# A change to a kernel

A Trainium2 kernel in raw Bass. Each change is traced through the code before it is run; then its result is given, and at the end why.

## The inputs

From the reference program:

~~~python
D_MODEL = 2048
BATCH = 1
SEQ = 256
DEPTH = 1
N_HEADS = 16
Q_LORA_RANK = 512
KV_LORA_RANK = 512
QK_NOPE_DIM = 128
QK_ROPE_DIM = 64
V_HEAD_DIM = 128
ROPE_THETA = 10000.0
ATTN_WIDTH = N_HEADS * V_HEAD_DIM
Q_BLOCK = 128
POOL_WIDTH = D_MODEL // 2
POOL_WINDOWS = (2, 4, 8, 16)
POOL_GROUPS = len(POOL_WINDOWS)
POOL_GROUP_DIM = POOL_WIDTH // POOL_GROUPS
N_MEM = 256
MEM_HEADS = 4
MEM_HEAD_DIM = D_MODEL // MEM_HEADS
D_FF = 5632
CONV_WIDTH = 3
EPS = 1e-6
IN_SIZES = (Q_LORA_RANK, KV_LORA_RANK, QK_ROPE_DIM, POOL_WIDTH, D_MODEL, D_MODEL)
D_IN = Q_LORA_RANK + KV_LORA_RANK + QK_ROPE_DIM + POOL_WIDTH + 2 * D_MODEL
kernel_name = "hybrid_mla_pool_memxattn_convffn"
_drawn_inputs = setup_inputs
def setup_inputs(seed: int = 0) -> dict:
    key = jax.random.key(seed)
    ks = iter(jax.random.split(key, 40))
    L = DEPTH
    def w(shape, fan_in):
        return jax.random.normal(next(ks), shape, jnp.float32) * fan_in ** -0.5
    def gain(shape):
        return 1.0 + 0.05 * jax.random.normal(next(ks), shape, jnp.float32)
    x = jax.random.normal(next(ks), (BATCH, SEQ, D_MODEL), jnp.float32)
    mem = jax.random.normal(next(ks), (BATCH, N_MEM, D_MODEL), jnp.float32)
    offset = jax.random.randint(next(ks), (BATCH, 1), 0, 4096, jnp.int32)
    positions = (offset + jnp.arange(SEQ, dtype=jnp.int32)[None, :]).astype(jnp.int32)
    return {
        "x": x,
        "mem": mem,
        "positions": positions,
        "g_mix_pre": gain((L, D_MODEL)),
        "w_in": w((L, D_MODEL, D_IN), D_MODEL),
        "g_q_a": gain((L, Q_LORA_RANK)),
        "w_q_b": w((L, Q_LORA_RANK, N_HEADS * (QK_NOPE_DIM + QK_ROPE_DIM)), Q_LORA_RANK),
        "g_kv_a": gain((L, KV_LORA_RANK)),
        "w_kv_b": w((L, KV_LORA_RANK, N_HEADS * (QK_NOPE_DIM + V_HEAD_DIM)), KV_LORA_RANK),
        "w_attn_br": w((L, ATTN_WIDTH, D_MODEL), ATTN_WIDTH),
        "w_pool_grp": w((L, POOL_GROUPS, POOL_GROUP_DIM, POOL_GROUP_DIM), POOL_GROUP_DIM),
        "pool_scale": gain((L, POOL_WIDTH)),
        "w_pool_br": w((L, POOL_WIDTH, D_MODEL), POOL_WIDTH),
        "w_mix_out": w((L, D_MODEL, D_MODEL), D_MODEL),
        "g_mix_post": gain((L, D_MODEL)),
        "g_mem_pre": gain((L, D_MODEL)),
        "g_mem_kv": gain((L, D_MODEL)),
        "w_mem_q": w((L, D_MODEL, D_MODEL), D_MODEL),
        "w_mem_kv": w((L, D_MODEL, 2 * D_MODEL), D_MODEL),
        "w_mem_o": w((L, D_MODEL, D_MODEL), D_MODEL),
        "g_mem_post": gain((L, D_MODEL)),
        "g_ffn_pre": gain((L, D_MODEL)),
        "w_ffn_in": w((L, D_MODEL, 2 * D_FF), D_MODEL),
        "conv_w": w((L, CONV_WIDTH, 2 * D_FF), CONV_WIDTH),
        "conv_b": 0.01 * jax.random.normal(next(ks), (L, 2 * D_FF), jnp.float32),
        "w_ffn_out": w((L, D_FF, D_MODEL), D_FF),
        "g_ffn_post": gain((L, D_MODEL)),
    }
def setup_inputs(seed=0):
    import zlib
    import numpy as np
    out = dict(_drawn_inputs(seed))
    spreads = {}
    factors = {'g_q_a': 7.245, 'g_kv_a': 4.976, 'conv_b': 7.934, 'pool_scale': 7.794}
    for name, (base, spread) in spreads.items():
        noise = np.random.default_rng([zlib.crc32(name.encode()), seed]).standard_normal(out[name].shape)
        drawn = base * np.exp(spread * noise) if base else spread * noise
        out[name] = __import__('jax').numpy.asarray(drawn.astype(out[name].dtype))
    for name, factor in factors.items():
        out[name] = (out[name] * factor).astype(out[name].dtype)
    return out
~~~

## The kernel

This version passes the check below. Parts that the changes do not touch are left out, as marked.

~~~python
from contextlib import ExitStack
import numpy as np
import concourse.bass as bass
from concourse import mybir
ALU = mybir.AluOpType
ACT = mybir.ActivationFunctionType
AX = mybir.AxisListType
F32 = mybir.dt.float32
F32R = mybir.dt.float32r
I32 = mybir.dt.int32
P = 128
NEG = -1.0e30
# ... lines 13 to 21 left out
def hybrid_layer(nc, a, out, x3_spill):
    S, D = a["x"].shape[1:]
    TT = S // P
    KD = D // P
    QL = a["w_q_b"].shape[1]
    KL = QL // P
    NH = 16
    NOPE, ROPE, VD = 128, 64, 128
    HALF = ROPE // 2
    PW = a["w_pool_br"].shape[1]
    KP = PW // P
    DFF = a["w_ffn_out"].shape[1]
    KF = DFF // P
    NC = 512
    ND = D // NC
    NF = DFF // NC
# ... lines 38 to 40 left out
    MSCALE = float(MHD ** -0.5)
    V_LAT = 0
    V_POOLIN = V_LAT + 2 * KD // 2
    V_KPE = V_POOLIN + 2 * KD // 2
    V_GRP = V_KPE + 4
    V_YP = V_GRP + 4
# ... lines 47 to 50 left out
    V_MQ = V_MKV + 2 * ND * 8
    V_MO = V_MQ + ND * 8
    V_FIN = V_MO + ND * 8
    V_FOUT = V_FIN + 2 * NF * 8
    N_UNITS = V_FOUT + ND * 24
    U_LAT, U_POOLIN, U_KPE, U_YP, U_ATT = 0, 2, 4, 5, 9
# ... lines 57 to 59 left out
    U_MQ = U_MKV + 2 * ND
    U_MO = U_MQ + ND
    U_FIN = U_MO + ND
    U_FOUT = U_FIN + 2 * NF
    T_X, T_Q, T_C, T_D, T_Y, T_O = 0, 8, 10, 12, 16, 20
# ... lines 65 to 67 left out
    T_MOUT = T_X2 + 8
    T_X3 = T_MOUT + 8
    A_SET, A_KPE, A_PAIR = 0, 2, 3
# ... lines 71 to 79 stand in the diff
    w_grp = a["w_pool_grp"][0].rearrange("g (c p) d -> p (g c) d", p=P)
    C_Q, C_C, C_PE, C_U = 0, QL, 2 * QL, 2 * QL + ROPE
    C_GA, C_GP = C_U + PW, C_U + PW + D
    tok = a["x"][0].rearrange("(t p) d -> p t d", p=P)
    memtok = a["mem"][0].rearrange("(t p) d -> p t d", p=P)
    outtok = out[0].rearrange("(t p) d -> p t d", p=P)
    ctx = ExitStack()
    def sb(scope, name, shape, dt=F32):
        return scope.enter_context(nc.sbuf_tensor(name, shape, dt))
    def sem(name):
        return ctx.enter_context(nc.semaphore(name))
    raw = sb(ctx, "raw", [P, RAW_SLOTS, 2, 2 * NC])
# ... lines 92 to 99 stand in the diff
    std = sb(ctx, "std", [P, 9, TT])
    rstd = sb(ctx, "rstd", [P, 9, TT])
    life_a = ExitStack()
    actA = sb(life_a, "actA", [P, 2, KD, S], F32R)
    mixmem = ExitStack()
    actB = sb(mixmem, "actB", [P, 2, KD, S], F32R)
    bufX = sb(mixmem, "bufX", [P, TT, D])
    bufY = sb(mixmem, "bufY", [P, TT, D])
# ... lines 108 to 111 left out
    sinT = sb(mix, "sinT", [P, TT, HALF])
    kpeT = sb(mix, "kpeT", [ROPE, S])
# ... lines 114 to 119 stand in the diff
    pm0 = sb(early, "pm0", [P, 4, S])
    pm1 = sb(early, "pm1", [P, 4, P])
    pos_i = sb(early, "pos_i", [P, TT], I32)
# ... lines 123 to 157 left out
    life_a.close()
    tail = ExitStack()
# ... lines 160 to 165 stand in the diff
    mv_sb = bufY[:, :, NC:2 * NC]
    mp_sb = bufY[:, :, 2 * NC:2 * NC + S]
    mpT = bufY[:, :, 3 * NC:3 * NC + S]
    mqT = kch[:, :, :].rearrange("p t n -> p (t n)").rearrange("p (d s) -> p d s", s=S)
    bank = [ctx.enter_context(nc.psum_tensor(f"bank{i}", [P, 512], F32)) for i in range(8)]
    acc = bank[0:2]
# ... lines 172 to 185 stand in the diff
        "sq_done", "sum_done", "var_done", "std_done", "rstd_done"))
    rope_step, trig_ok, abs_ok, rope_ok, ang_ok = (sem(n) for n in (
        "rope_step", "trig_ok", "abs_ok", "rope_ok", "ang_ok"))
    s_filled, s_max, s_nmax, s_exp, s_rsum, s_norm = (sem(n) for n in (
        "s_filled", "s_max", "s_nmax", "s_exp", "s_rsum", "s_norm"))
    mp_ok = sem("mp_ok")
    mrg_mul, mrg_ok = sem("mrg_mul"), sem("mrg_ok")
    mem_in, x_again, gpost_in = sem("mem_in"), sem("x_again"), sem("gpost_in")
    y_gained, res_done = sem("y_gained"), sem("res_done")
    mv_ok, m_filled, m_max, m_nmax, m_exp, m_rsum, m_norm = (sem(n) for n in (
        "mv_ok", "m_filled", "m_max", "m_nmax", "m_exp", "m_rsum", "m_norm"))
    mpT_filled, mpT_out = sem("mpT_filled"), sem("mpT_out")
    spill, x3_in, stored = sem("spill"), sem("x3_in"), sem("stored")
    ga_filled, ua_filled, conv_step, gconv, uconv, gelu_ok, f_mul, f_hi, f_lo = (sem(n) for n in (
# ... lines 200 to 212 left out
    SQ = {}
    count = 0
    for n, parts in ((N_X, 8), (N_Q, 2), (N_C, 2), (N_MEM, 8), (N_Y1, 8), (N_X2, 8), (N_Y2, 8), (N_X3, 8), (N_Y3, 8)):
        SQ[n] = count
# ... lines 217 to 219 left out
    def _(sp):
        def load(c, cs, src, n, kts=4):
            s = cs % RAW_SLOTS
            if not (isinstance(c, int) and c < RAW_SLOTS):
                sp.wait_ge(lo_done, 2 * c - 2 * RAW_SLOTS + 2)
            if n == NC:
                dst = raw[:, s, :, :].rearrange("p u (k n) -> p (u k) n", n=n)[:, 0:kts, :]
                sp.dma_start(dst, src).then_inc(w_loaded[s], 32)
            else:
                per = kts // 2
# ... lines 230 to 247 stand in the diff
            load(V_KPE // 2 + j, j, w_in[:, 8 * j:8 * j + 8, C_PE:C_PE + ROPE], ROPE, 8)
        for j in range(2):
# ... lines 250 to 337 left out
    def _(pe):
        def unit(v, vs, lhs, kts, n, u, first, last):
            s = vs % AHEAD
            pe.wait_ge(lo_done, v + 1)
            for t in range(TT):
                if first and not (isinstance(u, int) and u == 0):
                    pe.wait_ge(acc_out[t], u)
                for kk, k in enumerate(kts):
                    hi, lo = lhs(0, k)[:, t * P:(t + 1) * P], lhs(1, k)[:, t * P:(t + 1) * P]
                    wh, wl = whi[:, s, kk * n:(kk + 1) * n], wlo[:, s, kk * n:(kk + 1) * n]
                    f, l = first and kk == 0, last and kk == len(kts) - 1
                    pe.matmul(acc[t][:, 0:n], hi, wh, start=f, stop=False)
                    pe.matmul(acc[t][:, 0:n], hi, wl, start=False, stop=False)
                    mm = pe.matmul(acc[t][:, 0:n], lo, wh, start=False, stop=l)
                if last and t == 0:
                    mm.then_inc(acc0_ready, 1)
            mm.then_inc(w_used, 1)
        def lhsA(part_, k):
            return actA[:, part_, k, :]
        def lhsB(part_, k):
            return actB[:, part_, k, :]
# ... lines 359 to 393 stand in the diff
                t_fill(T_Q + (v - 10) // 2, (v - 10) // 2, zlat[:, 0, :, :], v - 10)
        for v in range(16):
            unit(V_POOLIN + v, v, lhsA, (2 * (v % 8), 2 * (v % 8) + 1), NC, U_POOLIN + v // 8, v % 8 == 0, v % 8 == 7)
            if v in (2, 4):
                pe.wait_ge(acc_out[0], U_LAT + 2)
                pe.wait_ge(acc_out[1], U_LAT + 2)
                t_fill(T_C + (v - 2) // 2, (v - 2) // 2, zlat[:, 1, :, :], v - 2)
        def pooled(f):
            t_wait(T_D + f)
            for j in range(2):
# ... lines 404 to 406 left out
                mm = pe.matmul(tr[f % 2][:, o + P:o + S], bufY[:, 1, k * P:(k + 1) * P], pm1[:, f, :],
                               start=False, stop=True)
            mm.then_inc(t_filled, 1)
        pe.wait_ge(pm_ok, 8)
        for v in range(4):
            unit(V_KPE + v, v, lhsA, range(4 * v, 4 * v + 4), ROPE, U_KPE, v == 0, v == 3)
            if v == 0:
                for t in range(TT):
                    pe.wait_ge(acc_out[t], U_POOLIN + 2)
# ... lines 416 to 418 left out
                pooled(2)
                pooled(3)
# ... lines 421 to 430 stand in the diff
                    dh, dl = lhsB(0, 2 * g + c), lhsB(1, 2 * g + c)
                    pe.matmul(dst, wh, dh, start=(c == 0), stop=False)
# ... lines 433 to 448 stand in the diff
                pair, fs = 2 * i + m, A_PAIR + 5 * m
                for k in range(12):
# ... lines 451 to 457 left out
                    if k in (5, 6):
                        h = k - 5
                        for t in range(TT):
                            pe.wait_ge(acc_out[t], u + 2)
# ... lines 462 to 506 left out
        def column(v, u, lhs, job):
            for k in range(8):
                unit(v + k, k, lhs, (2 * k, 2 * k + 1), NC, u, k == 0, k == 7)
                job(k)
# ... lines 511 to 619 left out
        def a_fill(m, i, banks, done):
            for t in range(TT):
                pe.wait_ge(acc_out[t], U_FIN + 2 * i + m + 1)
            if m == 1 or not isinstance(i, int) or i > 0:
                pe.wait_ge(gconv, 2 * i + 2 * m)
            for b in range(2):
                for j in range(2):
                    for t in range(TT):
                        mm = pe.transpose(banks[b][:, j * S + t * P:j * S + (t + 1) * P],
                                          a_sb[:, m, t, (2 * b + j) * P:(2 * b + j + 1) * P], ident[:, :])
                mm.then_inc(done, 1)
# ... lines 631 to 650 stand in the diff
        def lhsG(h, k):
# ... lines 652 to 667 left out
    def _(act):
        def hi(v, vs):
            if isinstance(v, int) and v >= N_UNITS:
                return
            c = (vs // 2) % RAW_SLOTS
            turn = v // 8 if isinstance(v, int) else None
            act.wait_ge(w_loaded[c], 32 * (turn + 1))
            if v >= AHEAD:
                act.wait_ge(w_used, v - AHEAD + 1)
            w = width(v)
            act.activation(whi[:, vs % AHEAD, 0:w], raw[:, c, vs % 2, 0:w], ACT.Copy).then_inc(hi_done, 1)
# ... lines 679 to 690 left out
        def evac(u, v, dst, n=None, width=NC, func=ACT.Copy):
            if n is not None:
                act.wait_ge(rstd_done, n + 1)
            for t in range(TT):
                if t == 0:
                    act.wait_ge(acc0_ready, u + 1)
                else:
                    act.wait_ge(w_used, v + 1)
                scale = 1.0 if n is None else rstd[:, n, t:t + 1]
                act.activation(dst[t], acc[t][:, 0:width], func, scale=scale).then_inc(acc_out[t], 1)
        def square(n, k, src, dst=None):
            j, t = k // 2, k % 2
            if SQ[n] + k > 0:
                act.wait_ge(sq_done, SQ[n] + k)
            act.activation(sc[0][:, :], src, ACT.Square,
                           accum_out=part[:, n, t, j:j + 1] if dst is None else dst).then_inc(sq_done, 1)
# ... lines 707 to 749 stand in the diff
            if k % 8 == 7:
                for t in range(TT):
# ... lines 752 to 760 stand in the diff
            if k % 8 == 7:
                evac(U_POOLIN + k // 8, V_POOLIN + k,
# ... lines 763 to 766 left out
            if k in (2, 4):
                f = (k - 2) // 2
                t_split(T_C + f, f, [lat[:, 0, KL + 2 * f + j, :] for j in range(2)], G_KV + 2 * f)
# ... lines 770 to 784 stand in the diff
                    if k == 3:
# ... lines 786 to 791 stand in the diff
                pair, fs = 2 * i + m, A_PAIR + 5 * m
                for k in range(12):
# ... lines 794 to 809 left out
                    if k in (8, 9):
                        h = k - 8
                        act.wait_ge(s_nmax, 2 * pair + h + 1)
                        for t in range(TT):
                            pr = prob[:, h, t * P:(2 * t + 1) * P]
                            act.activation(pr, pr, ACT.Exp, bias=nmax[:, h, t:t + 1], scale=SCALE,
                                           accum_out=ssum[:, h, t:t + 1]).then_inc(s_exp, 1)
# ... lines 817 to 820 left out
        def merged(n):
            def job(k):
                if k in (2, 3):
                    t_split(T_MRG + 2 * n + k - 2, k - 2, [actA[:, 0, 4 * n + 2 * (k - 2) + j, :] for j in range(2)])
# ... lines 825 to 840 stand in the diff
            return [buf[:, t, bass.ds(n * NC, NC)] for t in range(TT)]
# ... lines 842 to 844 left out
        act.wait_ge(t_out, T_O + 8)
# ... lines 846 to 857 left out
        column(V_MIX, U_MIX, 0, chunk(bufY, 0), None, mem_squares, y=N_Y1)
# ... lines 859 to 864 left out
        column(V_MIX, U_MIX, 1, chunk(bufY, 1), None, mem_split, y=N_Y1)
# ... lines 866 to 891 left out
        def mem_head(n):
            def job(k):
# ... lines 894 to 896 left out
                if k == 2:
                    act.wait_ge(m_nmax, n + 1)
                    for t in range(TT):
                        act.activation(mp_sb[:, t, :], sc[0][:, t * S:(t + 1) * S], ACT.Exp, bias=mnmax[:, t:t + 1],
                                       scale=MSCALE, accum_out=msum[:, t:t + 1]).then_inc(m_exp, 1)
# ... lines 902 to 912 left out
        def last_head(k):
            if k == 5:
# ... lines 915 to 917 left out
                act.dma_start(gpost, a["g_mem_post"].broadcast_to([P, D])).then_inc(gpost_in, 16)
# ... lines 919 to 952 stand in the diff
            ffn_turn(i, False)
# ... lines 954 to 960 stand in the diff
                    act.wait_ge(w_used, V_FOUT)
                    act.dma_start(x3[:, :, :], x3_spill.rearrange("(t p) d -> p t d", p=P)).then_inc(x3_in, 16)
                if first and k in (3, 5):
                    up_hi(NF - 1, k // 4)
# ... lines 965 to 976 stand in the diff
        fout(ND - 1, False)
        root(N_Y3)
    @block.vector
    def _(dve):
        def lo(v, vs):
            c, w = (vs // 2) % RAW_SLOTS, width(vs)
            dve.wait_ge(hi_done, v + 1)
            dve.tensor_tensor(wlo[:, vs % AHEAD, 0:w], raw[:, c, vs % 2, 0:w], f32(whi[:, vs % AHEAD, 0:w]),
                              ALU.subtract).then_inc(lo_done, 1)
        def lo_at(base, i, per, k):
            v = base + k + AHEAD + i * per
# ... lines 988 to 1001 stand in the diff
            return [[buf[:, h, k + j, :] for j in range(2)] for h in range(2)]
        def norm(n, parts, width=D):
            dve.wait_ge(sq_done, SQ[n] + parts)
            dve.tensor_reduce(ssq[:, n, :], part[:, n, :, :], AX.X, ALU.add).then_inc(sum_done, 1)
            dve.wait_ge(sum_done, n + 1)
            dve.tensor_scalar(var[:, n, :], ssq[:, n, :], 1.0 / width, EPS, ALU.mult, ALU.add).then_inc(var_done, 1)
            dve.wait_ge(std_done, n + 1)
            dve.reciprocal(rstd[:, n, :], std[:, n, :]).then_inc(rstd_done, 1)
        steps = [0]
        def step(op):
            op.then_inc(rope_step, 1)
            steps[0] += 1
            dve.wait_ge(rope_step, steps[0])
        def rotate(xs, first_step, rotations):
            if not isinstance(rotations, int):
                dve.wait_ge(rope_ok, rotations)
            for h, x in enumerate(xs):
                x1, x2 = x[:, :, 0:HALF], x[:, :, HALF:ROPE]
                dve.tensor_tensor(rope_part(h, 0), x1, cosT[:, :, :], ALU.mult)
                dve.tensor_tensor(rope_part(h, 1), x2, sinT[:, :, :], ALU.mult)
                dve.tensor_tensor(rope_part(h, 2), x2, cosT[:, :, :], ALU.mult)
                last = dve.tensor_tensor(rope_part(h, 3), x1, sinT[:, :, :], ALU.mult)
            last.then_inc(rope_step, 1)
            dve.wait_ge(rope_step, first_step + 1)
            for h, x in enumerate(xs):
                dve.tensor_tensor(x[:, :, 0:HALF], rope_part(h, 0), rope_part(h, 1), ALU.subtract)
                last = dve.tensor_tensor(x[:, :, HALF:ROPE], rope_part(h, 2), rope_part(h, 3), ALU.add)
            last.then_inc(rope_ok, 1)
        def rope_part(h, j):
# ... lines 1031 to 1044 stand in the diff
                for t in range(TT):
                    step(dve.tensor_scalar(ang[:, t, :], invf[:, :], posf[:, t:t + 1], None, ALU.mult))
# ... lines 1047 to 1050 left out
                                                  in1=ang[:, :, :], op0=ALU.mult, op1=ALU.add))
                step(dve.tensor_scalar(ang[:, :, :], ang[:, :, :], 3.1415925, -3.1415925, ALU.min, ALU.max))
# ... lines 1053 to 1063 stand in the diff
            if k == 0:
                norm(N_C, 2, QL)
# ... lines 1066 to 1083 stand in the diff
        dve.wait_ge(consts_ok, 3)
        with dve.Fori(0, NH // 4) as i:
            for m in range(2):
                u, pair = U_ATT + 6 * i + 3 * m, 2 * i + m
                def row_max(h):
                    n = 2 * pair + h
                    dve.wait_ge(s_filled, n + 1)
                    dve.tensor_tensor(prob[:, h, 0:P], sc[h][:, 0:P], mask[:, 0:P], ALU.add).then_inc(s_max, 1)
# ... lines 1092 to 1121 left out
        def column(base, n, job):
            for k in range(8):
                lo_at(base, n, 8, k)
                job(k)
# ... lines 1126 to 1144 left out
        def mem_split(k):
            if k == 0:
                norm(N_MEM, 8)
            t_split(T_MEM + k, k, *tiles(actB, 2 * k), G_MEMKV + 2 * k)
# ... lines 1149 to 1155 stand in the diff
                                     op0=ALU.mult, op1=ALU.add).then_inc(res_done, 1)
        def x2_job(k):
            if k == 0:
# ... lines 1159 to 1165 stand in the diff
        def x2_split(k):
            if k == 0:
# ... lines 1168 to 1172 left out
        def mem_head(n):
            def job(k):
# ... lines 1175 to 1193 left out
        def last_head(k):
            if k == 5:
                mem_head(ND - 1)(5)
                mem_head(ND - 1)(6)
# ... lines 1198 to 1205 stand in the diff
            for x, y, w in tile:
                dve.tensor_scalar(y, x, w[2], w[3], ALU.mult, ALU.add).then_inc(conv_step, 1)
# ... lines 1208 to 1211 left out
            for j, (x, y, w) in enumerate(tile):
                dve.wait_ge(conv_step, first_step + j + 3)
                last = dve.scalar_tensor_tensor(out=y[:, 2:S], in0=x[:, 0:S - 2], scalar=w[0], in1=y[:, 2:S],
# ... lines 1215 to 1227 left out
        def up_job(i, k):
            if k in (1, 3):
                up_conv(i, k // 2)
            if k in (4, 6):
# ... lines 1232 to 1242 stand in the diff
                if not first:
                    up_job(i - 1, k)
                if k in (9, 11):
# ... lines 1246 to 1255 stand in the diff
        def fout(n, first):
            for k in range(24):
# ... lines 1258 to 1264 left out
        fout(ND - 1, False)
        norm(N_Y3, 8)
# ... lines 1267 to 1273 stand in the diff
        "w_mem_kv", "w_mem_o", "g_mem_post", "g_ffn_pre", "w_ffn_in", "conv_w", "conv_b", "w_ffn_out", "g_ffn_post"]
def kernel(**inputs):
# ... lines 1276 to 1285 left out
    spill = nc.dram_tensor("x3_spill", shape[1:], F32, kind="Internal").ap()
# ... lines 1287 to 1289 left out
~~~

## The check

Each version is built for the chip and then run in the instruction-level simulator with its race detector on. The run must end, and the outputs must be finite and agree with the reference within bounds. A version can fail by a data race, a semaphore race, a deadlock, NaN or inf, wrong values, a read of memory that it has not written, or a refusal by the build. The simulator fills memory that was never written with NaN and refuses most reads of bytes that still belong to an earlier tile. The race detector takes semaphore waits and drains, with what follows from them, as order. Queue order serves between TensorE's matmuls and transposes, except in the row-tile case below; on another engine it does not order a compute instruction's write after an earlier compute instruction's read, whatever the distance. It also counts as data races, when nothing orders them, two engines on one PSUM bank and 32-partition quadrant, reads included; two matmuls from different row tiles of one tiling mode into one bank and quadrant; and two Pool instructions in which different Q7 cores both read or both write the same 16 partitions, the cores being counted from each operand's start partition. A wait on an engine's compute instruction covers its earlier compute instructions. Most reads of SBUF or PSUM bytes last written under another tensor's name are refused, padding included.

## Change 1, to the kernel above

~~~diff
--- before.py
+++ after.py
@@ -71,9 +71,9 @@
     A_MK = A_PAIR + 5 * NH // 2
     A_MQ = A_MK + 2 * ND
     N_X, N_Q, N_C, N_MEM, N_Y1, N_X2, N_Y2, N_X3, N_Y3 = range(9)
-    G_MIX, G_MEM, G_MEMKV, G_FFN = 0, KD, 2 * KD, 3 * KD
-    G_Q, G_KV, G_POOL = 4 * KD, 4 * KD + KL, 4 * KD + 2 * KL
-    NG = 4 * KD + 2 * KL + KP
+    G_MEM, G_MEMKV, G_FFN = 0, KD, 2 * KD
+    G_Q, G_KV, G_POOL = 3 * KD, 3 * KD + KL, 3 * KD + 2 * KL
+    NG = 3 * KD + 2 * KL + KP
     def rows(name):
         return a[name][0].rearrange("(k p) n -> p k n", p=P)
     w_in, w_qb, w_kvb = rows("w_in"), rows("w_q_b"), rows("w_kv_b")
@@ -92,8 +92,9 @@
     whi = sb(ctx, "whi", [P, AHEAD, 2 * NC], F32R)
     wlo = sb(ctx, "wlo", [P, AHEAD, 2 * NC], F32R)
     ident = sb(ctx, "ident", [P, P])
-    gcol = sb(ctx, "gcol", [P, NG])
-    ccol = sb(ctx, "ccol", [P, 4, 2 * KF])
+    gmix = sb(ctx, "gmix", [P, KD])
+    cols = sb(ctx, "cols", [P, 8 * KF + NG])
+    warm = sb(ctx, "warm", [P, TT])
     part = sb(ctx, "part", [P, 9, TT, 4])
     ssq = sb(ctx, "ssq", [P, 9, TT])
     var = sb(ctx, "var", [P, 9, TT])
@@ -114,6 +115,7 @@
     ropet = sb(mix, "ropet", [P, 4, TT * 2 * HALF])
     early = ExitStack()
     grow = sb(early, "grow", [NG, P])
+    gmrow = sb(early, "gmrow", [KD, P])
     crow = sb(early, "crow", [2 * KF, 4, P])
     zlat = sb(early, "zlat", [P, 2, TT, QL])
     kpe = sb(early, "kpe", [P, TT, ROPE])
@@ -160,6 +162,8 @@
     y3 = sb(tail, "y3", [P, TT, D])
     x3 = sb(tail, "x3", [P, TT, D])
     tail.close()
+    ccol = cols[:, 0:8 * KF].rearrange("p (c f) -> p c f", c=4)
+    gcol = cols[:, 8 * KF:8 * KF + NG]
     gpost = memv[:, 0, :]
     gpost3 = a_sb[:, :, :, :].rearrange("p a t n -> p (a t n)")
     mq_sb = bufY[:, :, 0:NC]
@@ -172,14 +176,15 @@
     tr = bank[2:4]
     sc = bank[4:6]
     at = bank[6:8]
+    four = bank[2:4] + bank[6:8]
     w_loaded = [sem(f"w_loaded{s}") for s in range(RAW_SLOTS)]
     hi_done, lo_done, w_used = sem("hi_done"), sem("lo_done"), sem("w_used")
     acc0_ready = sem("acc0_ready")
     acc_out = [sem("acc0_out"), sem("acc1_out")]
     t_filled, t_hi, t_out = sem("t_filled"), sem("t_hi"), sem("t_out")
     at_filled, at_out = sem("at_filled"), sem("at_out")
-    x_in = [sem("x_in0"), sem("x_in1")]
-    g_in, c_in, pos_in = sem("g_in"), sem("c_in"), sem("pos_in")
+    x_in = [sem(f"x_in{q}") for q in range(ND)]
+    gm_in, g_in, c_in, pos_in = sem("gm_in"), sem("g_in"), sem("c_in"), sem("pos_in")
     ident_ok, consts_ok, pm_ok, pm_step = sem("ident_ok"), sem("consts_ok"), sem("pm_ok"), sem("pm_step")
     part_zero, cols_ok = sem("part_zero"), sem("cols_ok")
     sq_done, sum_done, var_done, std_done, rstd_done = (sem(n) for n in (
@@ -230,18 +235,16 @@
                 for h in range(2):
                     dst = raw[:, s, h, 0:per * n].rearrange("p (k n) -> p k n", n=n)
                     sp.dma_start(dst, src[:, h * per:(h + 1) * per, :]).then_inc(w_loaded[s], 16)
-        for name, row, k in (("g_mix_pre", G_MIX, KD), ("g_mem_pre", G_MEM, KD), ("g_mem_kv", G_MEMKV, KD),
-                             ("g_ffn_pre", G_FFN, KD), ("g_q_a", G_Q, KL), ("g_kv_a", G_KV, KL),
-                             ("pool_scale", G_POOL, KP)):
-            sp.dma_start(grow[row:row + k, :], a[name][0].rearrange("(k p) -> k p", p=P)).then_inc(g_in, 16)
-        for h in range(2):
-            sp.dma_start(bufX[:, :, h * D // 2:(h + 1) * D // 2],
-                         tok[:, :, h * D // 2:(h + 1) * D // 2]).then_inc(x_in[h], 16)
+        def x_quarter(q):
+            sp.dma_start(bufX[:, :, q * NC:(q + 1) * NC], tok[:, :, q * NC:(q + 1) * NC]).then_inc(x_in[q], 16)
         def column(c, w, col, n=NC, kd=KD):
             for j in range(kd // 4):
                 load(c + j, j, w[:, 4 * j:4 * j + 4, bass.ds(col, n)], n)
-        for n in range(2):
-            column(V_LAT // 2 + 4 * n, w_in, C_Q + n * NC)
+        for j, quarters in enumerate(((0,), (1, 2), (3,), ())):
+            for q in quarters:
+                x_quarter(q)
+            load(j, j, w_in[:, 4 * j:4 * j + 4, C_Q:C_Q + NC], NC)
+        column(V_LAT // 2 + 4, w_in, C_Q + NC)
         for n in range(2):
             column(V_POOLIN // 2 + 4 * n, w_in, C_U + n * NC)
         for j in range(2):
@@ -359,35 +362,40 @@
         def t_wait(f):
             if not (isinstance(f, int) and f < 2):
                 pe.wait_ge(t_out, f - 1)
-        def t_fill(f, fs, src, k):
-            t_wait(f)
+        def t_fill(f, fs, src, k, banks=tr):
+            if banks is tr:
+                t_wait(f)
+            elif fs >= 4:
+                pe.wait_ge(t_out, f - 3)
             for j in range(2):
                 for t in range(TT):
                     o = j * S + t * P
-                    mm = pe.transpose(tr[fs % 2][:, o:o + P], src[:, t, (k + j) * P:(k + j + 1) * P], ident[:, :])
+                    mm = pe.transpose(banks[fs % len(banks)][:, o:o + P], src[:, t, (k + j) * P:(k + j + 1) * P], ident[:, :])
             mm.then_inc(t_filled, 1)
         def at_wait(f):
             if not (isinstance(f, int) and f < 2):
                 pe.wait_ge(at_out, f - 1)
         pe.wait_ge(ident_ok, 1)
-        pe.wait_ge(g_in, 16 * 7)
-        pe.transpose(at[0][:, 0:NG], grow[:, :], ident[0:NG, 0:NG]).then_inc(at_filled, 1)
-        pe.wait_ge(x_in[0], 16)
-        t_fill(T_X, 0, bufX, 0)
-        t_fill(T_X + 1, 1, bufX, 2)
+        pe.wait_ge(gm_in, 16)
+        pe.transpose(sc[1][:, 0:KD], gmrow[:, :], ident[0:KD, 0:KD]).then_inc(at_filled, 1)
+        def x_fill(k):
+            if k % 2 == 0:
+                pe.wait_ge(x_in[k // 2], 16)
+            t_fill(T_X + k, k, bufX, 2 * k, four)
+        x_fill(0)
+        x_fill(1)
         for v in range(16):
-            if v < 6:
-                if v == 2:
-                    pe.wait_ge(x_in[1], 16)
-                t_fill(T_X + v + 2, v, bufX, 2 * (v + 2))
             if v < 8:
                 pe.wait_ge(t_out, T_X + v + 1)
             unit(V_LAT + v, v, lhsA, (2 * (v % 8), 2 * (v % 8) + 1), NC, U_LAT + v // 8, v % 8 == 0, v % 8 == 7)
+            for k in (2, 3) if v == 0 else (v + 3,) if v < 5 else ():
+                x_fill(k)
             if v == 8:
                 pe.wait_ge(c_in, 32)
+                pe.wait_ge(g_in, 16 * 6)
                 for j in range(4):
-                    mm = pe.transpose(at[1][:, j * 2 * KF:(j + 1) * 2 * KF], crow[:, j, :], ident[0:2 * KF, 0:2 * KF])
-                mm.then_inc(at_filled, 1)
+                    pe.transpose(at[1][:, j * 2 * KF:(j + 1) * 2 * KF], crow[:, j, :], ident[0:2 * KF, 0:2 * KF])
+                pe.transpose(at[1][:, 8 * KF:8 * KF + NG], grow[:, :], ident[0:NG, 0:NG]).then_inc(at_filled, 1)
             if v in (10, 12):
                 pe.wait_ge(acc_out[0], U_LAT + 1)
                 pe.wait_ge(acc_out[1], U_LAT + 1)
@@ -421,10 +429,11 @@
         for g in range(4):
             pe.wait_ge(lo_done, V_GRP + g + 1)
             pe.wait_ge(t_out, T_D + g + 1)
-            t_wait(T_Y + g)
+            if g < 2:
+                t_wait(T_Y + g)
             s = (V_GRP + g) % AHEAD
             for j in range(2):
-                dst = tr[g % 2][:, j * S:(j + 1) * S]
+                dst = four[g][:, j * S:(j + 1) * S]
                 for c in range(2):
                     o = c * 2 * P + j * P
                     wh, wl = whi[:, s, o:o + P], wlo[:, s, o:o + P]
@@ -433,16 +442,17 @@
                     pe.matmul(dst, wl, dh, start=False, stop=False)
                     mm = pe.matmul(dst, wh, dl, start=False, stop=(c == 1))
             mm.then_inc(w_used, 1)
+        with pe.Fori(0, ND // 2) as i:
+            for m in range(2):
+                for k in range(4):
+                    if m == 0:
+                        pe.wait_ge(t_out, T_Y + k + 1)
+                    unit(V_YP + 8 * i + 4 * m + k, 4 * m + k,
+                         lambda h, kt: lhsB(h, KP + kt), (2 * k, 2 * k + 1), NC, U_YP + 2 * i + m, k == 0, k == 3)
         pe.wait_ge(rope_ok, 1)
         for t in range(TT):
             mm = pe.transpose(at[A_KPE % 2][0:ROPE, t * P:(t + 1) * P], kpe[:, t, :], ident[:, :])
         mm.then_inc(at_filled, 1)
-        pe.wait_ge(t_out, T_Y + 4)
-        with pe.Fori(0, ND // 2) as i:
-            for m in range(2):
-                for k in range(4):
-                    unit(V_YP + 8 * i + 4 * m + k, 4 * m + k,
-                         lambda h, kt: lhsB(h, KP + kt), (2 * k, 2 * k + 1), NC, U_YP + 2 * i + m, k == 0, k == 3)
         with pe.Fori(0, NH // 4) as i:
             for m in range(2):
                 v, u, f = V_ATT + 24 * i + 12 * m, U_ATT + 6 * i + 3 * m, A_PAIR + 10 * i + 5 * m
@@ -631,20 +641,21 @@
         def ffn_turn(i, first):
             for k in range(16):
                 if first and k < 8:
-                    if k < 6:
-                        if k % 2 == 0:
-                            pe.wait_ge(res_done, 8 + k + 4)
-                        t_fill(T_X3 + k + 2, k, bufX, 2 * (k + 2))
                     pe.wait_ge(t_out, T_X3 + k + 1)
                 unit(V_FIN + 16 * i + k, k, lhsA, (2 * (k % 8), 2 * (k % 8) + 1), NC, U_FIN + 2 * i + k // 8,
                      k % 8 == 0, k % 8 == 7)
+                if first and k < 4:
+                    x3_fill(k + 4)
                 if k == 1 and not first:
                     a_fill(1, i - 1, at, ua_filled)
                 if k == 9:
                     a_fill(0, i, sc, ga_filled)
-        pe.wait_ge(res_done, 8 + 2)
-        t_fill(T_X3, 0, bufX, 0)
-        t_fill(T_X3 + 1, 1, bufX, 2)
+        def x3_fill(k):
+            if k % 2 == 0:
+                pe.wait_ge(res_done, 8 + k + 2)
+            t_fill(T_X3 + k, k, bufX, 2 * k, four)
+        for k in range(4):
+            x3_fill(k)
         ffn_turn(0, True)
         with pe.Fori(1, NF) as i:
             ffn_turn(i, False)
@@ -707,43 +718,49 @@
         def root(n):
             act.wait_ge(var_done, n + 1)
             act.activation(std[:, n, :], var[:, n, :], ACT.Sqrt).then_inc(std_done, 1)
-        def t_split(f, fs, dst, scale=None, ready=None):
+        def t_split(f, fs, dst, scale=None, ready=None, banks=tr, gains=gcol):
             if ready is None:
                 act.wait_ge(t_filled, filled(f))
             else:
                 act.wait_ge(w_used, ready)
             for j in range(2):
-                act.activation(dst[j], tr[fs % 2][:, j * S:(j + 1) * S], ACT.Copy,
-                               scale=1.0 if scale is None else gcol[:, scale + j:scale + j + 1]).then_inc(t_hi, 1)
+                act.activation(dst[j], banks[fs % len(banks)][:, j * S:(j + 1) * S], ACT.Copy,
+                               scale=1.0 if scale is None else gains[:, scale + j:scale + j + 1]).then_inc(t_hi, 1)
         def at_copy(f, fs, dst, width=512, parts=P):
             act.wait_ge(at_filled, f + 1)
             act.activation(dst, at[fs % 2][0:parts, 0:width], ACT.Copy).then_inc(at_out, 1)
+        act.dma_start(gmrow[:, :], a["g_mix_pre"][0].rearrange("(k p) -> k p", p=P)).then_inc(gm_in, 16)
+        act.dma_start(pos_i[:, :], a["positions"][0].rearrange("(t p) -> p t", p=P),
+                      allow_slow_non_contiguous=True).then_inc(pos_in, 16)
+        for name, row, k in (("g_mem_pre", G_MEM, KD), ("g_mem_kv", G_MEMKV, KD), ("g_ffn_pre", G_FFN, KD),
+                             ("g_q_a", G_Q, KL), ("g_kv_a", G_KV, KL), ("pool_scale", G_POOL, KP)):
+            act.dma_start(grow[row:row + k, :], a[name][0].rearrange("(k p) -> k p", p=P)).then_inc(g_in, 16)
         act.dma_start(crow[:, 0:3, :], a["conv_w"][0].rearrange("c (f p) -> f c p", p=P)).then_inc(c_in, 16)
         act.dma_start(crow[:, 3, :], a["conv_b"][0].rearrange("(f p) -> f p", p=P)).then_inc(c_in, 16)
-        act.dma_start(pos_i[:, :], a["positions"][0].rearrange("(t p) -> p t", p=P),
-                      allow_slow_non_contiguous=True).then_inc(pos_in, 16)
-        at_copy(A_SET, 0, gcol[:, :], NG)
+        act.wait_ge(at_filled, 1)
+        act.activation(gmix[:, :], sc[1][:, 0:KD], ACT.Copy).then_inc(at_out, 1)
         act.wait_ge(at_out, 1)
-        for k in range(4):
-            t_split(T_X + k, k, [actA[:, 0, 2 * k + j, :] for j in range(2)], G_MIX + 2 * k)
+        def x_split(k):
+            t_split(T_X + k, k, [actA[:, 0, 2 * k + j, :] for j in range(2)], 2 * k, banks=four, gains=gmix)
+        for k in (0, 2):
+            x_split(k)
+            x_split(k + 1)
             hi(k, k)
+            hi(k + 1, k + 1)
         act.wait_ge(part_zero, 1)
         for k in range(16):
             if k < 4:
-                t_split(T_X + k + 4, k, [actA[:, 0, 2 * k + 8 + j, :] for j in range(2)], G_MIX + 2 * k + 8)
+                x_split(k + 4)
             if k % 8 == 7:
                 evac(U_LAT + k // 8, V_LAT + k, [zlat[:, k // 8, t, :] for t in range(TT)], N_X)
             hi_at(V_LAT, 0, 16, k)
             if k < 4:
-                if k == 2:
-                    act.wait_ge(x_in[1], 16)
-                if k == 0:
-                    act.wait_ge(x_in[0], 16)
+                act.wait_ge(x_in[k], 16)
                 for t in range(TT):
                     square(N_X, 2 * k + t, bufX[:, t, k * NC:(k + 1) * NC])
-            if k == 4:
+            if k == 5:
                 root(N_X)
-            if k == 5:
+            if k == 15:
                 act.wait_ge(ang_ok, 1)
                 act.activation(sinT[:, :, :], ang[:, :, :], ACT.Sin).then_inc(trig_ok, 1)
                 act.activation(cosT[:, :, :], turns[:, :, :], ACT.Sin).then_inc(trig_ok, 1)
@@ -752,9 +769,10 @@
                     act.wait_ge(acc_out[t], U_LAT + k // 8 + 1)
                     square(N_Q + k // 8, t, zlat[:, k // 8, t, :])
             if k == 8:
-                at_copy(A_SET + 1, 1, ccol[:, :, :].rearrange("p c f -> p (c f)"), 8 * KF)
+                at_copy(A_SET + 1, 1, cols[:, :], 8 * KF + NG)
                 root(N_Q)
             if k in (10, 12):
+                act.wait_ge(at_out, 2)
                 f = (k - 10) // 2
                 t_split(T_Q + f, f, [lat[:, 0, 2 * f + j, :] for j in range(2)], G_Q + 2 * f)
         for k in range(16):
@@ -770,15 +788,14 @@
         for k in range(8):
             if k == 3:
                 evac(U_KPE, V_KPE + 3, [kpe[:, t, :] for t in range(TT)], N_X, ROPE)
+            if k >= 4:
+                g = k - 4
+                t_split(T_Y + g, g, [actB[:, 0, KP + 2 * g + j, :] for j in range(2)], G_POOL + 2 * g,
+                        V_GRP + g + 1, banks=four)
             hi_at(V_KPE, 0, 8, k)
             if k in (0, 2):
                 for f in (k, k + 1):
                     t_split(T_D + f, f, [actB[:, 0, 2 * f + j, :] for j in range(2)])
-            if k >= 4:
-                g = k - 4
-                t_split(T_Y + g, g, [actB[:, 0, KP + 2 * g + j, :] for j in range(2)], G_POOL + 2 * g,
-                        V_GRP + g + 1)
-        at_copy(A_KPE, A_KPE, kpeT[:, :], S, ROPE)
         with act.Fori(0, ND // 2) as i:
             for m in range(2):
                 for k in range(4):
@@ -786,6 +803,7 @@
                         evac(U_YP + 2 * i + m, V_YP + 8 * i + 4 * m + 3,
                              [bufY[:, t, bass.ds(i * 2 * NC + m * NC, NC)] for t in range(TT)])
                     hi_at(V_YP, i, 8, 4 * m + k)
+        at_copy(A_KPE, A_KPE, kpeT[:, :], S, ROPE)
         with act.Fori(0, NH // 4) as i:
             for m in range(2):
                 v, u, f = V_ATT + 24 * i + 12 * m, U_ATT + 6 * i + 3 * m, A_PAIR + 10 * i + 5 * m
@@ -825,16 +843,27 @@
             return job
         def nothing(k):
             pass
-        def column(base, u, n, i_dst, norm, job, y=None):
+        def branch_out(u, n, v, dst, y):
+            for t in range(TT):
+                if t == 0:
+                    act.wait_ge(acc0_ready, u + n + 1)
+                else:
+                    act.wait_ge(w_used, v + 1)
+                act.activation(dst[t], acc[t][:, :], ACT.Copy).then_inc(acc_out[t], 1)
+                act.wait_ge(acc_out[t], u + n + 1)
+                act.wait_ge(sq_done, SQ[y] + 2 * n + t)
+                act.activation(sc[0][:, :], dst[t], ACT.Square,
+                               accum_out=part[:, y, t, bass.ds(n, 1)]).then_inc(sq_done, 1)
+        def prewarm(n):
+            act.activation(warm[:, :], var[:, n, :], ACT.Sqrt)
+        def column(base, u, n, dst, norm, job, y=None):
             for k in range(8):
-                if k == 7:
-                    evac(u + n, base + 8 * n + 7, i_dst, norm)
+                if k == 7 and y is None:
+                    evac(u + n, base + 8 * n + 7, dst, norm)
                 if k == 7 and y is not None:
-                    for t in range(TT):
-                        act.wait_ge(acc_out[t], u + n + 1)
-                        act.wait_ge(sq_done, SQ[y] + 2 * n + t)
-                        act.activation(sc[0][:, :], i_dst[t], ACT.Square,
-                                       accum_out=part[:, y, t, bass.ds(n, 1)]).then_inc(sq_done, 1)
+                    branch_out(u, n, base + 8 * n + 7, dst, y)
+                    if y == N_Y2 and isinstance(n, int) and n == ND - 1:
+                        root(y)
                 hi_at(base, n, 8, k)
                 job(k)
         def chunk(buf, n):
@@ -919,34 +948,38 @@
             elif k != 6:
                 mem_head(ND - 1)(k)
         column(V_MO, U_MO, 0, chunk(bufY, 0), None, last_head, y=N_Y2)
-        with act.Fori(1, ND) as n:
+        with act.Fori(1, ND - 1) as n:
             column(V_MO, U_MO, n, chunk(bufY, n), None, nothing, y=N_Y2)
+        column(V_MO, U_MO, ND - 1, chunk(bufY, ND - 1), None, lambda k: prewarm(N_X2) if k == 6 else None, y=N_Y2)
         def up_hi(i, b):
             act.wait_ge(f_mul, 2 * i + b + 1)
             act.activation(gT[:, 0, bass.ds(4 * i + 2 * b, 2), :], cu[:, 2 * b:2 * b + 2, :], ACT.Copy).then_inc(f_hi, 1)
         def ffn_turn(i, first):
             for k in range(16):
+                if first and k < 4:
+                    x3_split(k + 4)
                 if first and k < 8:
-                    t_split(T_X3 + k, k, [actA[:, 0, 2 * k + j, :] for j in range(2)], G_FFN + 2 * k)
-                    if k % 2 == 0:
-                        for t in range(TT):
-                            act.wait_ge(res_done, 8 + k + t + 1)
-                            square(N_X3, k + t, bufX[:, t, k // 2 * NC:(k // 2 + 1) * NC])
-                    if k == 7:
-                        root(N_X3)
-                        act.wait_ge(res_done, 16)
-                        act.dma_start(x3_spill.rearrange("(t p) d -> p t d", p=P), bufX[:, :, :]).then_inc(spill, 16)
+                    for q in ((0, 1), (2, 3), (4,), (5,), (6,), (7,), (), ())[k]:
+                        act.wait_ge(res_done, 8 + q + 1)
+                        square(N_X3, q, bufX[:, q % 2, q // 2 * NC:(q // 2 + 1) * NC])
                 if k % 8 == 7:
                     m = k // 8
                     evac(U_FIN + 2 * i + m, V_FIN + 16 * i + k, [a_sb[:, m, t, :] for t in range(TT)], N_X3)
                 hi_at(V_FIN, i, 16, k)
+                if first and k == 6:
+                    root(N_X3)
+                    act.wait_ge(res_done, 16)
+                    act.dma_start(x3_spill.rearrange("(t p) d -> p t d", p=P), bufX[:, :, :]).then_inc(spill, 16)
                 if not first and k in (3, 5):
                     up_hi(i - 1, k // 4)
                 if k == 13:
                     act.wait_ge(gconv, 2 * i + 2)
                     g = cg[:, :, :].rearrange("p f s -> p (f s)")
                     act.activation(g, g, ACT.Gelu_apprx_tanh).then_inc(gelu_ok, 1)
-        root(N_Y2)
+        def x3_split(k):
+            t_split(T_X3 + k, k, [actA[:, 0, 2 * k + j, :] for j in range(2)], G_FFN + 2 * k, banks=four)
+        for k in range(4):
+            x3_split(k)
         ffn_turn(0, True)
         act.wait_ge(spill, 16)
         with act.Fori(1, NF) as i:
@@ -954,7 +987,7 @@
         def fout(n, first):
             for k in range(24):
                 if k == 23:
-                    evac(U_FOUT + n, V_FOUT + 24 * n + 23, chunk(y3, n))
+                    branch_out(U_FOUT, n, V_FOUT + 24 * n + 23, chunk(y3, n), N_Y3)
                 if not (isinstance(n, int) and n == ND - 1 and k >= 20):
                     hi_at(V_FOUT, n, 24, k)
                 if first and k == 0:
@@ -965,12 +998,8 @@
                 if first and k == 6:
                     act.wait_ge(ua_filled, 2 * NF)
                     act.dma_start(gpost3, a["g_ffn_post"].broadcast_to([P, D])).then_inc(gpost_in, 16)
-                if k == 23:
-                    for t in range(TT):
-                        act.wait_ge(acc_out[t], U_FOUT + n + 1)
-                        act.wait_ge(sq_done, SQ[N_Y3] + 2 * n + t)
-                        act.activation(sc[0][:, :], chunk(y3, n)[t], ACT.Square,
-                                       accum_out=part[:, N_Y3, t, bass.ds(n, 1)]).then_inc(sq_done, 1)
+                if isinstance(n, int) and n == ND - 1 and k == 22:
+                    prewarm(N_X3)
         fout(0, True)
         with act.Fori(1, ND - 1) as n:
             fout(n, False)
@@ -988,14 +1017,14 @@
             if isinstance(v, int) and v >= N_UNITS:
                 return
             lo(v, base + k + AHEAD if not isinstance(v, int) else v)
-        def t_split(f, fs, hi_, lo_, scale=None):
+        def t_split(f, fs, hi_, lo_, scale=None, banks=tr, gains=gcol):
             dve.wait_ge(t_hi, 2 * f + 2)
             for j in range(2):
-                src = tr[fs % 2][:, j * S:(j + 1) * S]
+                src = banks[fs % len(banks)][:, j * S:(j + 1) * S]
                 if scale is None:
                     op = dve.tensor_tensor(lo_[j], src, f32(hi_[j]), ALU.subtract)
                 else:
-                    op = dve.scalar_tensor_tensor(out=lo_[j], in0=src, scalar=gcol[:, scale + j:scale + j + 1],
+                    op = dve.scalar_tensor_tensor(out=lo_[j], in0=src, scalar=gains[:, scale + j:scale + j + 1],
                                                   in1=f32(hi_[j]), op0=ALU.mult, op1=ALU.subtract)
             op.then_inc(t_out, 1)
         def tiles(buf, k):
@@ -1031,14 +1060,18 @@
             return ropet[:, j, h * TT * HALF:(h + 1) * TT * HALF].rearrange("p (t c) -> p t c", t=TT)
         dve.memset(part[:, :, :, :], 0.0).then_inc(part_zero, 1)
         dve.wait_ge(at_out, 1)
-        for k in range(4):
-            t_split(T_X + k, k, *tiles(actA, 2 * k), G_MIX + 2 * k)
+        def x_split(k):
+            t_split(T_X + k, k, *tiles(actA, 2 * k), 2 * k, four, gmix)
+        for k in (0, 2):
+            x_split(k)
+            x_split(k + 1)
             lo(k, k)
+            lo(k + 1, k + 1)
         for k in range(16):
             if k < 4:
-                t_split(T_X + k + 4, k, *tiles(actA, 2 * k + 8), G_MIX + 2 * k + 8)
+                x_split(k + 4)
             lo_at(V_LAT, 0, 16, k)
-            if k == 3:
+            if k == 14:
                 dve.wait_ge(pos_in, 16)
                 dve.wait_ge(consts_ok, 1)
                 step(dve.tensor_copy(posf[:, :], pos_i[:, :]))
@@ -1053,11 +1086,12 @@
                 step(dve.scalar_tensor_tensor(out=turns[:, :, :], in0=ang[:, :, :], scalar=-1.0, in1=ang[:, :, :],
                                               op0=ALU.mult, op1=ALU.min))
                 dve.tensor_scalar(turns[:, :, :], turns[:, :, :], float(np.pi / 2), None, ALU.add).then_inc(ang_ok, 1)
-            if k == 4:
+            if k == 5:
                 norm(N_X, 8)
             if k == 8:
                 norm(N_Q, 2, QL)
             if k in (10, 12):
+                dve.wait_ge(at_out, 2)
                 t_split(T_Q + (k - 10) // 2, (k - 10) // 2, *tiles(lat, k - 10), G_Q + k - 10)
         for k in range(16):
             lo_at(V_POOLIN, 0, 16, k)
@@ -1066,18 +1100,17 @@
             if k in (2, 4):
                 t_split(T_C + (k - 2) // 2, (k - 2) // 2, *tiles(lat, KL + k - 2), G_KV + k - 2)
         for k in range(8):
+            if k >= 4:
+                t_split(T_Y + k - 4, k - 4, *tiles(actB, KP + 2 * (k - 4)), G_POOL + 2 * (k - 4), four)
             lo_at(V_KPE, 0, 8, k)
             if k in (0, 2):
                 for f in (k, k + 1):
                     t_split(T_D + f, f, *tiles(actB, 2 * f))
-            if k == 3:
-                dve.wait_ge(trig_ok, 2)
-                for t in range(TT):
-                    dve.wait_ge(acc_out[t], U_KPE + 1)
-                rotate([kpe[:, :, :]], steps[0], 0)
-                steps[0] += 1
-            if k >= 4:
-                t_split(T_Y + k - 4, k - 4, *tiles(actB, KP + 2 * (k - 4)), G_POOL + 2 * (k - 4))
+        dve.wait_ge(trig_ok, 2)
+        for t in range(TT):
+            dve.wait_ge(acc_out[t], U_KPE + 1)
+        rotate([kpe[:, :, :]], steps[0], 0)
+        steps[0] += 1
         with dve.Fori(0, ND // 2) as i:
             for k in range(8):
                 lo_at(V_YP, i, 8, k)
@@ -1149,7 +1182,7 @@
         column(V_MIX, 1, mem_split)
         with dve.Fori(2, ND) as n:
             column(V_MIX, n, nothing)
-        def residual(n, r, q, y, x, dst, gained):
+        def residual(n, q, y, x, dst, gained):
             t, o = q % 2, slice(q // 2 * NC, (q // 2 + 1) * NC)
             dve.wait_ge(y_gained, gained + q + 1)
             dve.scalar_tensor_tensor(out=dst[:, t, o], in0=y[:, t, o], scalar=rstd[:, n, t:t + 1], in1=x[:, t, o],
@@ -1159,7 +1192,7 @@
                 norm(N_Y1, 8)
                 dve.wait_ge(rstd_done, N_Y1 + 1)
                 dve.wait_ge(x_again, 16)
-            residual(N_Y1, 0, k, bufY, bufX, bufX, 0)
+            residual(N_Y1, k, bufY, bufX, bufX, 0)
         column(V_MKV, 0, x2_job)
         with dve.Fori(1, ND) as n:
             column(V_MKV, n, nothing)
@@ -1198,8 +1231,15 @@
             elif k != 6:
                 mem_head(ND - 1)(k)
         column(V_MO, 0, last_head)
-        with dve.Fori(1, ND) as n:
+        with dve.Fori(1, ND - 1) as n:
             column(V_MO, n, nothing)
+        for k in range(8):
+            if k == 7:
+                norm(N_Y2, 8)
+                dve.wait_ge(rstd_done, N_Y2 + 1)
+                for q in range(4):
+                    residual(N_Y2, q, bufY, bufX, bufX, 8)
+            lo_at(V_MO, ND - 1, 8, k)
         def conv(src, dst, col, first_step, done):
             tile = [(src[:, j * S:(j + 1) * S], dst[:, j, :],
                      [ccol[:, c, bass.ds(col + j, 1)] for c in range(4)]) for j in range(2)]
@@ -1232,11 +1272,11 @@
                 up_lo(i, k // 2 - 2)
         def ffn_turn(i, first):
             for k in range(16):
-                if first and k < 8:
-                    t_split(T_X3 + k, k, *tiles(actA, 2 * k), G_FFN + 2 * k)
-                    if k in (0, 2, 4):
-                        residual(N_Y2, 0, k + 2, bufY, bufX, bufX, 8)
-                        residual(N_Y2, 0, k + 3, bufY, bufX, bufX, 8)
+                if first and k == 0:
+                    for q in (6, 7):
+                        residual(N_Y2, q, bufY, bufX, bufX, 8)
+                if first and k < 4:
+                    x3_split(k + 4)
                 lo_at(V_FIN, i, 16, k)
                 if first and k == 6:
                     norm(N_X3, 8)
@@ -1246,10 +1286,14 @@
                     b = k // 2 - 4
                     dve.wait_ge(ga_filled, 2 * i + b + 1)
                     conv(sc[b], cg[:, 2 * b:2 * b + 2, :], 4 * i + 2 * b, 16 * i + 4 * b, gconv)
-        norm(N_Y2, 8)
-        dve.wait_ge(rstd_done, N_Y2 + 1)
-        residual(N_Y2, 0, 0, bufY, bufX, bufX, 8)
-        residual(N_Y2, 0, 1, bufY, bufX, bufX, 8)
+        def x3_split(k):
+            t_split(T_X3 + k, k, *tiles(actA, 2 * k), G_FFN + 2 * k, four)
+        x3_split(0)
+        x3_split(1)
+        for q in (4, 5):
+            residual(N_Y2, q, bufY, bufX, bufX, 8)
+        x3_split(2)
+        x3_split(3)
         ffn_turn(0, True)
         with dve.Fori(1, NF) as i:
             ffn_turn(i, False)
@@ -1267,7 +1311,7 @@
         dve.wait_ge(rstd_done, N_Y3 + 1)
         dve.wait_ge(x3_in, 16)
         for q in range(8):
-            residual(N_Y3, 0, q, y3, x3, y3, 16)
+            residual(N_Y3, q, y3, x3, y3, 16)
     ctx.close()
 _INS = ["x", "mem", "positions", "g_mix_pre", "w_in", "g_q_a", "w_q_b", "g_kv_a", "w_kv_b", "w_attn_br",
         "w_pool_grp", "pool_scale", "w_pool_br", "w_mix_out", "g_mix_post", "g_mem_pre", "g_mem_kv", "w_mem_q",
~~~

### Trace

1. Hunks in order.
- The gain table loses G_MIX, so NG = 48 + 8 + 8 = 64.
- SBUF gains `gmix`, `cols` (ccol and gcol become views of it), `warm` and `gmrow`.
- `four` = banks 2, 3, 6, 7. `x_in` becomes four semaphores and `gm_in` is new.
- SP interleaves x quarters with w_in loads; the gain loads move to the ACT queue.
- PE: `x_fill` over four banks, column constants at v == 8, T_Y groups in `four`, and the kpe transposes moved after YP, with per-k t_out waits in YP.
- FFN: `x3_fill` over `four`.
- ACT: `x_split`, Sin at k == 15, T_Y before hi_at, kpeT copy after YP, `branch_out`, `prewarm`, and root(N_Y2) inside the last MO column.
- DVE: matching splits, angles at k == 14, rotate after the KPE loop, and residuals 0-3 in the last MO column.

2. Sizes. The row is 8*44 + 64 = 416 fp32, within one 512-column bank. `cols` takes 1664 B, with gmix 64 and warm 8: 1736 B against 320 + 1408 = 1728 before. `gmrow` adds 512 B in `early`. The total cannot be formed from the printed lines, and growth is small. `ccol` is c-major with f = 88, matching `at[1][:, j * 2 * KF:...]`, and gcol starts at 352, where the grow transpose lands.

3. Are all bytes of grow written before the read? Rows 0-15, 16-31, 32-47, 48-51, 52-55 and 56-63 come from six DMAs; PE waits `g_in, 16 * 6` and `c_in, 32`. gmrow is waited by gm_in at 16. The transposes of 88 and 64 rows share bank 7. Both start at row 0, so they are not separate row tiles side by side, and the column ranges are disjoint. By the Trainium skill's PSUM page transposes packed into one bank, all with `psum_accumulate_flags=0x1`, are fine because nothing accumulates, so here clearing the bits harms nothing.

4. Startup, could it deadlock? ACT issues its DMAs, waits at_filled 1, copies sc[1] to gmix and raises at_out to 1; DVE waits for that. PE fills 0 and 1 (banks 2, 3), then waits t_out 1. ACT splits 0, 1 and does hi 0, 1; DVE splits 0, 1 and does lo 0, 1. PE unit 0 needs lo_done 1, which is there; then it fills 2 and 3 into banks 6, 7. ACT and DVE split 2, 3 and convert 2, 3. Unit 1 runs, then x_fill(4) waits t_out >= 1, which is the release of bank 2. Unit 2 then fill 5 (t_out 2), unit 3 then fill 6 (t_out 3). Unit 4 needs lo_done 5 and t_out 5: both come from k = 0 on DVE, whose split needs only fill 4. Then comes fill 7 (t_out 4), and split 7 at k = 3 follows. No cycle.

5. x quarters. Fill k reads columns 256k to 256k+255; the waits at even k on `x_in[k // 2]` cover fills k and k+1. Squares at k wait `x_in[k]`. SP issues every quarter before load 3, so a raw-slot wait at c = 4 cannot hold x back. Squares make eight increments by k = 3; norm and root both sit at k = 5 after their conversions, before evac at 7.

6. Is gcol read too early? T_Q at k = 10 has `wait_ge(at_out, 2)` on both ACT and DVE, after at_copy at ACT k == 8. PE writes bank 7 at v = 8 after unit 7 waited t_out T_X + 8, so fill 7 is fully read.

7. Angles. DVE computes at k = 14 and ACT waits ang_ok at k = 15, after hi_at. The steps shown need Pool's consts and pos_in, not that ACT work. Lines 1047-1050 are left out. Rotate then waits trig_ok 2 and U_KPE + 1, both issued before the YP loop by ACT.

8. T_Y in `four`. Groups 0 and 1 use banks 2 and 3, with t_wait giving t_out 15 and 16, so T_D + 2 and T_D + 3 are out. Group 2 uses bank 6, last held by fill 6. Group 3 uses bank 7, last the constants; PE's t_wait(T_C) needs t_out 9, reached on DVE only after at_out 2. ACT reads group g after w_used V_GRP + g + 1, and DVE after t_hi. YP unit k reads tiles KP + 2k and KP + 2k + 1, exactly T_Y + k, and waits T_Y + k + 1. No missing wait.

9. kpe after YP. Transposes write bank 6 after t_out T_Y + 4 was waited in YP's k = 3. at_filled still goes 1, 2, 3, and at_out likewise. A_PAIR = 3 in bank 7 requires at_out 2, and bank 7's T_Y + 3 is out; A_PAIR + 1 in bank 6 requires at_out 3, the kpeT copy. Does something aliasing `early` get written while kpe is still needed? ACT's attention work follows the kpeT copy, which waits on the transposes; DVE's prob write waits s_filled. Pool's allocation and writes are left out, so nothing is charged there.

10. `branch_out`. At t = 0 it waits acc0_ready, copies, waits acc_out, waits sq_done and squares into sc[0]. At t = 1 it waits w_used v + 1, and its sq_done wait is one higher, so the two scratch writes are ordered. Counts: SQ[y] + 2n + t gives SQ + 0, 1 at n = 0 and SQ + 6, 7 at n = 3. Does the t = 0 square now collide on bank 4? It sits past acc0_ready of unit 7, which covers PE's jobs through k = 6. In fout, the acc_out/gconv chain lies behind. `prewarm` reads var slices that ACT has waited for and writes only warm; the two warm writes have many ACT-DVE round trips between them.

11. Last MO column. ACT k = 7: branch_out, root(N_Y2), hi_at. DVE k = 7: norm, four residuals, lo_at. Unit 31's weights were converted at k = 3, so PE can finish it; sq_done reaches SQ + 8, var_done lets root run and std_done returns. Neither needs conversion 7. Residuals 0-3 wait y_gained 9 to 12 from Pool, whose lines are left out; its post gain was loaded in column 0. The Python n = 3 index against the loop's slot index differs by 24 units, harmless for the slot moduli used when the conversion count is 8 per turn.

12. FFN start. PE fills 0, 1 at res_done 10 and 2, 3 at 12, both already supplied before DVE's x3_split(0). Banks 6 and 7 had mem-head data; res_done 10 follows std_done 5 and so all earlier ACT reads, and DVE's own. Fill 4 after unit 0 waits 14 and t_out T_X3 + 1: DVE does residuals 4, 5 after split 1, independent of fill 4. Residuals 6, 7 come before split 4, and fill 6 waits 16. Fills 5 and 7 ride on 14 and 16. Unit 4 needs lo from k = 0, after split 4: supplied.

13. Squares N_X3: q in 0, 1 / 2, 3 / 4 / 5 / 6 / 7 makes eight, each behind res_done 8 + q + 1. Norm and root meet at k = 6, before evac at 7. a_fill into sc at k = 9 waits acc_out of that evac, which covers the squares in bank 4. The at banks are refilled only at turn 1, after t_out T_X3 + 8.

14. Weighing. No certain fault appears. The riskiest new access is the four-bank rotation through banks 6 and 7 shared with the at copies; `elif fs >= 4: pe.wait_ge(t_out, f - 3)` and DVE's `wait_ge(at_out, 2)` close it. Residual risk lies in unseen Pool lines and memory aliased with `early`. The forecast is a pass.

Verdict before the run: it passes the check (chance of passing: 82 in 100).

### Result

The version passed the check.

## Why change 1 passed

A near version failed with a data race:

~~~text
RaceCondition: Single-core race (core 0)
READ(cols) without proper synchronization with prior op WRITE(cols) which is Activation instruction #54, but this READ is only synchronized with Activation instructions through #53.
Prior Instruction I-5624 : ACT Activation wait:S[at_filled]>=2 out=[dt.float32@cols_set:[[416, 128], [1, 416]]] in=[dt.float32@bank7_set:[[512, 128], [1, 416]], 0, 1, 0] func=ActivationFunctionType.Copy  update:S[at_out]++1
[cut]
~~~

From that version to this one:

~~~diff
--- before.py
+++ after.py
@@ -773,4 +773,5 @@
                 root(N_Q)
             if k in (10, 12):
+                act.wait_ge(at_out, 2)
                 f = (k - 10) // 2
                 t_split(T_Q + f, f, [lat[:, 0, 2 * f + j, :] for j in range(2)], G_Q + 2 * f)
@@ -1091,4 +1092,5 @@
                 norm(N_Q, 2, QL)
             if k in (10, 12):
+                dve.wait_ge(at_out, 2)
                 t_split(T_Q + (k - 10) // 2, (k - 10) // 2, *tiles(lat, k - 10), G_Q + k - 10)
         for k in range(16):
~~~

The exposed spot is the merged constants copy. ACT's `at_copy(A_SET + 1, 1, cols[:, :], 8 * KF + NG)` now fills `gcol` at k == 8, and two turns later `t_split(T_Q + f, ...)` reads `gcol` as its scale on ACT and as its scalar on DVE. The old kernel filled `gcol` first and put `wait_ge(at_out, 1)` before any split; that wait now covers only `gmix`.

The near version lacked both `wait_ge(at_out, 2)` lines. Its message names the copy as Activation #54, writing `cols` with 416 columns and incrementing `at_out`, and a read ordered only through #53. The reader is cut off. It is likely ACT's own split: DVE first waits `t_hi` and, through `norm(N_Q, ...)`, `std_done`, both raised by ACT instructions after the copy, and such a wait covers earlier ones. ACT waits on nothing raised after #54.

The rule comes from the check's text and the message: on ACT, queue order alone does not order a read after a write. The wait for `at_out` at 2 supplies the order, and the same value keeps PE's later use of bank 7 behind the copy. Chip behaviour of the near version: not run.

The trace in hindsight. The forecast was right. Step 6 decided it, naming `wait_ge(at_out, 2)` on both engines. Step 12 is false in "res_done 10 follows std_done 5": `N_Y2` is 6, so `norm(N_Y2, 8)` waits `std_done` for 7; the order it argues still holds. The other numbers of step 12 recount correctly. The pass settles, for the simulator, the space and Pool-side doubts. Steps 7, 9 and 11 touched left-out lines; step 10's remark on the gconv chain in fout was loose.

To carry over. When a change merges or moves the write of a constant table, find the first reader on each engine, the writing engine included, and check that before the read there is a wait on a semaphore raised by that write or by a later compute instruction of the writing engine, or, where the reader is on the writing engine itself, an explicit drain, or else an order that follows from such waits and drains.
